# A change to a kernel

A Trainium2 kernel in raw Bass. Each change is traced through the code before it is run; then its result is given, and at the end why.

## The inputs

From the reference program:

~~~python
D_MODEL = 1024
BATCH = 1
SEQ = 512
DEPTH = 2
A_HEADS = 4
A_DK = 128
A_DV = 128
A_KD = A_HEADS * A_DK
A_WIDTH = A_HEADS * A_DV
A_CHUNK = 64
B_Q_HEADS = 8
B_KV_HEADS = 2
B_HEAD_DIM = 64
B_WIDTH = B_Q_HEADS * B_HEAD_DIM
B_KV_WIDTH = B_KV_HEADS * B_HEAD_DIM
WINDOW = 128
ROPE_DIM = B_HEAD_DIM // 4
ROPE_THETA = 500000.0
AB_IN_WIDTH = 2 * A_KD + 2 * A_WIDTH + B_WIDTH + 2 * B_KV_WIDTH
AB_OUT_WIDTH = A_WIDTH + B_WIDTH
POOL_WINDOWS = (2, 4, 8, 16)
POOL_GROUPS = 4
POOL_GROUP = D_MODEL // POOL_GROUPS
D_FF = 2816
CONV_WIDTH = 3
N_EVEN = (DEPTH + 1) // 2
N_ODD = DEPTH // 2
ALPHA = (2.0 * DEPTH) ** 0.25
BETA = (8.0 * DEPTH) ** -0.25
LN_EPS = 1e-5
RMS_EPS = 1e-6
F32 = jnp.float32
CTX_LEN = 256
GRID_W = 64
N_EVEN_2 = (DEPTH + 1) // 2
N_ODD_2 = DEPTH // 2
N_MOD = 6
EPS = 1e-6
MIX_WIDTH = D_MODEL
FOURIER_WIDTH = MIX_WIDTH // 2
FOURIER_GROUPS = 4
FOURIER_GROUP_DIM = FOURIER_WIDTH // FOURIER_GROUPS
GLA_HEADS = 4
GLA_DV = GLA_VAL_WIDTH // GLA_HEADS
def setup_inputs(seed=0):
    out = dict(first_inputs(seed))
    for name, value in second_inputs(seed + 1).items():
        if name != "x":
            out[name + "_2"] = value
    return out
def setup_inputs(seed=0):
    import zlib
    import numpy as np
    out = dict(_drawn_inputs(seed))
    spreads = {}
    factors = {'hgrn_norm_g': 8.0,
     'attn_sinks': 8.0,
     'pool_scale': 8.0,
     'ffn_conv_b': 8.0,
     'g_norm_mix_2': 3.739,
     'g_norm_ffn_2': 3.175,
     'g_norm_final_2': 2.723,
     'g_gla_out_2': 7.183,
     'g_q_2': 8.0,
     'g_k_2': 8.0,
     'b_ffn_conv_2': 3.739}
    for name, (base, spread) in spreads.items():
        noise = np.random.default_rng([zlib.crc32(name.encode()), seed]).standard_normal(out[name].shape)
        drawn = base * np.exp(spread * noise) if base else spread * noise
        out[name] = __import__('jax').numpy.asarray(drawn.astype(out[name].dtype))
    for name, factor in factors.items():
        out[name] = (out[name] * factor).astype(out[name].dtype)
    return out
~~~

## The kernel

This version passes the check below. Parts that the changes do not touch are left out, as marked.

~~~python
from contextlib import ExitStack
import itertools
import numpy as np
import concourse.bass as bass
from concourse import mybir
F32 = mybir.dt.float32
F32R = mybir.dt.float32r
I32 = mybir.dt.int32
U8 = mybir.dt.uint8
ALU = mybir.AluOpType
ACT = mybir.ActivationFunctionType
AX = mybir.AxisListType
# ... lines 13 to 38 left out
PORTIONS = ((0, 8), (8, 16), (16, 22))
# ... lines 40 to 50 left out
def _order():
# ... lines 52 to 66 left out
    for n, (first, end) in enumerate(PORTIONS):
        run(("up", 1, 0, n), "up10", 2 * first, 2 * (end - first))
        run(("down", 1, 0, n), f"down10_{n}", 0, KD, end - first)
# ... lines 70 to 97 left out
def bank_release(g):
    before = g - 4 if in_four(g) else buffer_before(g)
    return () if before is None or before < 0 else (RELEASE[before],)
# ... lines 101 to 118 left out
    def seen(self, name, key=None):
        return self.sem(name), self.table[name, key] if self.table else 1
# ... lines 121 to 133 left out
        self.tick, self.seen, self.made = signals.tick, signals.seen, signals.made
# ... lines 135 to 340 left out
def dve_add(k, g, f, tokens, gates):
    dve = k.nc.vector
    dve.wait_ge(*k.seen("product", g))
    for t0, tn, bank in segments(tokens):
        x = k.x[:, f, t0:t0 + tn]
        last = dve.scalar_tensor_tensor(x, k.ps[:, product_bank(g, bank), 0:tn], gates[bank], x, ALU.mult, ALU.add)
# ... lines 347 to 356 left out
def _spread(jobs, weights):
    slots, total, done, n, before = [], sum(weights), 0, 0, 0
    work = sum(len(j.vectors) for j in jobs)
    for w in weights:
        before += w
        first = n
        while n < len(jobs) and done + len(jobs[n].vectors) <= work * before / total + 1e-9:
            done += len(jobs[n].vectors)
# ... lines 365 to 389 left out
def dve_job(k, jobs, n):
# ... lines 391 to 395 left out
    if len(job.vectors) == 2:
        if n >= 2:
            dve.wait_ge(*k.seen("mods", jobs[n - 2].key))
        dve.tensor_tensor_reduce(k.m_term[n % 2][:, :], w, k.c_act[:, 1, :], 1.0, bias, ALU.mult, ALU.add, column(1)
# ... lines 400 to 404 left out
    dve.tensor_tensor_reduce(w, w, vector, 1.0, bias, ALU.mult, ALU.add, column(last)).then_inc(*k.tick("mods", job.key))
# ... lines 406 to 470 left out
def dve_shift(k, f):
    dve = k.nc.vector
    dve.wait_ge(*k.seen("shift_summed", f))
    dve.tensor_tensor(k.mod(0, 0, 0, f), shift_sum(k, f), k.col("ada_b", f), ALU.add).then_inc(*k.tick("mods", START[2 * f + 1].key))
def dve_start(k):
    dve = k.nc.vector
    dve.wait_ge(*k.seen("small", "first"))
    for name in ("ada_b", "mod_b"):
        scales = k.col(name, 0, 2 * NMOD).rearrange("p (l m f) -> p l m f", l=2, m=6)[:, :, 1::3, :]
        last = dve.tensor_scalar(scales, scales, 1.0, None, ALU.add)
# ... lines 481 to 648 left out
def dve_table(k, i):
# ... lines 650 to 657 left out
    dve.tensor_scalar(turns, ang, float(1.0 / TWO_PI), quarter, ALU.mult, ALU.add).then_inc(*step(0))
    dve.wait_ge(*k.seen("table_dve", (i, 0)))
    dve.tensor_scalar(turns, turns, 12582912.0, -12582912.0, ALU.add, ALU.add).then_inc(*step(1))
    src = ang
    for n, part in enumerate((6.28125, 0.0019350051879882812, 3.0199159819e-07)):
        dve.wait_ge(*k.seen("table_dve", (i, 1 + n)))
        dve.scalar_tensor_tensor(dst, turns, -part, src, ALU.mult, ALU.add).then_inc(*step(2 + n))
        src = dst
    dve.wait_ge(*k.seen("table_dve", (i, 4)))
    dve.tensor_scalar(dst, dst, quarter * TWO_PI, 3.1415925, ALU.add, ALU.min).then_inc(*step(5))
# ... lines 668 to 736 left out
def pe_scores(k, label, i, lhs, rhs, units, steps, some=(0, 1, 2)):
    pe, wide, groups = k.nc.tensor, is_wide(steps, i), score_groups(steps, i, len(units))
    before = i - 1 if i else None
    for g, (first, second, n) in enumerate(groups):
# ... lines 741 to 744 left out
        elif before is not None and is_wide(steps, before) and wide:
            pe.wait_ge(*k.seen("att", (label, before, g if g + 2 >= len(groups) else g + 2)))
        elif before is not None:
            pe.wait_ge(*k.seen("att", (label, before, len(score_groups(steps, before, len(units))) - 1 if wide or is_wide(steps, before) else g)))
# ... lines 749 to 913 left out
def dve_hg_gates(k, step):
# ... lines 915 to 921 left out
    elif step == 1:
# ... lines 923 to 929 left out
        dve.tensor_scalar(one_less, raw, -1.0, 1.0, ALU.mult, ALU.add).then_inc(*k.tick("hg_lb", 4))
    else:
# ... lines 932 to 935 left out
        for h in range(4):
            at = slice(h * LAT, (h + 1) * LAT)
            dve.tensor_scalar(kk[:, at], kk[:, at], one_less[:, h:h + 1], None, ALU.mult)
            last = dve.tensor_scalar(f[:, at], f[:, at], one_less[:, h:h + 1], raw[:, h:h + 1], ALU.mult, ALU.add)
        last.then_inc(*k.tick("hg_k"))
def dve_hg_logs(k):
# ... lines 942 to 945 left out
    for h in range(4):
        at = slice(h * LAT, (h + 1) * LAT)
        last = dve.tensor_tensor_scan(b[:, at], k.mean[:, :], f[:, at], 0.0, ALU.mult, ALU.add)
# ... lines 949 to 977 left out
def dve_hg_states(k):
# ... lines 979 to 982 left out
    for c in range(1, NC - 1):
        dve.wait_ge(*k.seen("state_add", ("h", c)))
        dve.wait_ge(*k.seen("state", ("h", c)))
        for h in range(H):
            last = dve.scalar_tensor_tensor(state[:, h, c + 1, :], state[:, h, c, :], k.mean[:, h * NC + c:h * NC + c + 1],
                                            k.ps[:, state_bank(c), h * P:(h + 1) * P], ALU.mult, ALU.add)
# ... lines 989 to 1016 left out
def dve_wa_rope(k, j):
# ... lines 1018 to 1025 left out
    dve.tensor_tensor(x, x, k.turned1, ALU.add).then_inc(*k.tick("roped", (j, "sum")))
# ... lines 1027 to 1154 left out
def dve_wa_maxima(k, n):
# ... lines 1156 to 1160 left out
    for heads, banks in pieces:
        got = k.ps[:, banks, :].rearrange("p b (i k) -> p (b i) k", k=nk)
        last = dve.scalar_tensor_tensor(sn[:, heads, :], got, 64 ** -0.5, mask.to_broadcast([P, heads.stop - heads.start, nk]), ALU.mult, ALU.add)
# ... lines 1164 to 1171 left out
def dve_wa_probs(k, n):
# ... lines 1173 to 1175 left out
    dve.tensor_tensor(rs, rs, es, ALU.add).then_inc(*k.tick("wa_dve", (n, 4)))
# ... lines 1177 to 1201 left out
def dve_sum_x(k, st, f):
# ... lines 1203 to 1208 left out
    dve.tensor_tensor(total, st_value(k, st, 0)[0] if f == 1 else total, x, ALU.add).then_inc(*k.tick("sum_x", (st, f)))
def dve_sum_squares(k, st, f):
# ... lines 1211 to 1216 left out
    dve.tensor_tensor(squares, st_value(k, st, 0)[1] if f == 1 else squares, q, ALU.add).then_inc(*k.tick("summing", (st, f)))
# ... lines 1218 to 1286 left out
def dve_residual(k, base, tokens, gates, st, slots=None, x_ready=None, ahead=0):
    for n in range(KD + 1):
        if n == 1 and x_ready:
            k.nc.vector.wait_ge(*k.seen(*x_ready))
        if n:
            dve_add(k, base + n - 1, n - 1, tokens, gates(n - 1))
# ... lines 1293 to 1308 left out
def act_norm(k, which, split=None):
# ... lines 1310 to 1339 left out
def dve_coefficients1(k, layer, m, which, mods):
# ... lines 1341 to 1352 left out
    dve.tensor_tensor(b, b, shift, ALU.add).then_inc(*k.tick("coef", (which, 1)))
def dve_norm(k, which, split=None):
# ... lines 1355 to 1451 left out
def dve_ffn(k, block, layer, tokens, gates, x_ready, st, coefficients, aside=None):
    for half in range(2):
# ... lines 1454 to 1465 left out
        if half:
            coefficients()
            dve_residual(k, base, tokens, gates, st, slots)
        for n in range(0 if half else KD):
# ... lines 1470 to 1474 left out
            if n:
                dve_add(k, base + n - 1, n - 1, tokens, gates(n - 1))
            for j in slots[n] if slots else ():
                dve_job(k, FFN_JOBS, j)
        if not half:
            dve_add(k, base + KD - 1, KD - 1, tokens, gates(KD - 1))
def dve_up(k, block, layer, half, tokens, n):
    dve, f, g, j, part = k.nc.vector, k.ffns[block, layer], BASE["up", block, layer, half] + n, n // 2, n % 2
    skip, key = TALL - tokens, (block, layer, half, j)
    if part == 0 or block == 1:
        taps, _ = ffn_taps(k, block, layer, half, j, part)
        dve.wait_ge(*k.seen("centre", g))
        for i, (d, w) in enumerate(taps[1:]):
            if i:
                dve.wait_ge(*k.seen("tap", g))
            for t0, tn, bank in segments(tokens):
                lo, hi = max(d, 0), tn + min(d, 0)
                o = f["conv"][part][:, t0 - skip + lo:t0 - skip + hi]
                last = dve.scalar_tensor_tensor(o, k.ps[:, product_bank(g, bank), lo - d:hi - d], w, o, ALU.mult, ALU.add)
# ... lines 1494 to 1515 left out
def pool_scaled(k):
    pool = k.nc.gpsimd
    for f in range(KD):
        x = k.x[:, f, LATS]
        pool.wait_ge(*k.seen("modulated", (("ln", 1), f)))
        pool.tensor_scalar(x, x, k.coef[:, 2, 1, f:f + 1], k.coef[:, 3, 1, f:f + 1], ALU.mult, ALU.add).then_inc(*k.tick("pool_scaled", f))
# ... lines 1522 to 1541 left out
    last.then_inc(*k.tick("product", tile))
# ... lines 1543 to 1640 left out
def dve_pool_add(k, f):
# ... lines 1642 to 1644 left out
    dve.scalar_tensor_tensor(x, k.ps[:, pooled_bank(f), :], k.pgate[:, f:f + 1], x, ALU.mult, ALU.add).then_inc(*k.tick(*pool_added(f)))
# ... lines 1646 to 1737 left out
def dve_coefficients2(k, i, layer, m, which, segs=(0, 1)):
# ... lines 1739 to 1767 left out
def dve_rms_low(k, i, tokens, f, banks):
# ... lines 1769 to 1772 left out
    for t0, tn, bank in segments(tokens):
        if bank in banks:
            ts = slice(t0, t0 + tn)
            dve.wait_ge(*k.seen("h_hi", rms_part(i, f, bank)))
            dve.scalar_tensor_tensor(k.h_lo[:, f, ts], u[:, ts], k.coef[:, 1, bank, f:f + 1], k.h_hi[:, f, ts].bitcast(F32), ALU.add, ALU.subtract
# ... lines 1778 to 1804 left out
def dve_context(k, n):
    dve, total = k.nc.vector, k.sum1[:, 1, CONTEXT]
    if n == 2 or 4 <= n < 2 + KD:
# ... lines 1808 to 1811 left out
        dve.tensor_tensor(total, k.tmp[0][:, CONTEXT] if f == 1 else total, k.tmp[f % 2][:, CONTEXT], ALU.add).then_inc(*k.tick("context_sum", f))
# ... lines 1813 to 1931 left out
def dve_fo_fold(k, g):
# ... lines 1933 to 1938 left out
    for n, (t0, tn, _) in enumerate(FOLDED):
# ... lines 1940 to 1942 left out
        last = dve.scalar_tensor_tensor(left, left, 2.0, u[:, t0 + tn - 1:t0 + half:-1], ALU.mult, ALU.add)
# ... lines 1944 to 2098 left out
def dve_gl_gates(k, d):
# ... lines 2100 to 2106 left out
    for f in range(2):
        at = slice(f * TALL, (f + 1) * TALL)
        last = dve.tensor_tensor_scan(e[:, at], k.rstd[:, :], loga[:, at], 0.0, ALU.mult, ALU.add)
# ... lines 2110 to 2113 left out
    else:
        dve.tensor_tensor(e, e, loga, ALU.subtract).then_inc(*k.tick("gl_back", 0))
        dve.wait_ge(*k.seen("gl_back", 0))
        dve.tensor_tensor(k.gends[:, 1, :].unsqueeze(2), n3(e)[:, :, CHUNK - 1:CHUNK], n3(loga)[:, :, CHUNK - 1:CHUNK], ALU.add
# ... lines 2118 to 2183 left out
def pe_gl_states(k, h0):
    pe, (e0, e1), state = k.nc.tensor, gl_views(k)[2], gl_views(k)[4]
# ... lines 2186 to 2191 left out
    for h, c, d in adds:
        rows = slice((h % 2) * 64, (h % 2) * 64 + 64)
        last = pe.matmul(gl_mixed(k, h)[:, c * P:(c + 1) * P], state[rows, d, f * NC2 + c, :],
                         (e0, e1)[d][rows, f * TALL + c * CHUNK:f * TALL + (c + 1) * CHUNK], start=False, stop=(h, c, d) in ends.values())
# ... lines 2196 to 2216 left out
def act_gl_decays(k):
    act, (e0, e1), s16, steps = k.nc.scalar, gl_views(k)[2], 1.0 / 16.0, len(GL_STEPS)
# ... lines 2219 to 2221 left out
    act.activation(gl_decayed_keys(k, 1), e1, ACT.Exp, scale=s16).then_inc(*k.tick("kd_decay", ("g", 1)))
# ... lines 2223 to 2226 left out
    act.activation(e1, e1, ACT.Exp, scale=s16).then_inc(*k.tick("q_decay", ("g", 1)))
# ... lines 2228 to 2266 left out
def dve_gl_first(k):
    dve, (_, kk, (e0, e1), doubled, _) = k.nc.vector, gl_views(k)
# ... lines 2269 to 2274 left out
def dve_gl_args(k, level):
    dve, (e0, e1), half = k.nc.vector, gl_views(k)[2], 1 << level
    keys, queries, b0, b1 = (runs(a, 2 * half) for a in (*gl_pair(k, level), e0, e1))
    left, right = slice(0, half), slice(half, 2 * half)
    mid0, mid1 = (part(b, slice(m, m + 1)).to_broadcast([*keys.shape[:-1], half]) for b, m in ((b0, half - 1), (b1, half)))
    dve.tensor_tensor(part(keys, left), mid0, part(b0, left), ALU.subtract)
    dve.tensor_tensor(part(queries, right), part(b0, right), mid0, ALU.subtract)
    dve.tensor_tensor(part(keys, right), part(b1, right), mid1, ALU.subtract)
    dve.tensor_tensor(part(queries, left), mid1, part(b1, left), ALU.subtract).then_inc(*k.tick("decay_arg", ("g", level)))
def dve_gl_level(k, i, copies_first):
    dve = k.nc.vector
    if i == 0:
        dve.wait_ge(*k.seen("zeroed", "g"))
    if copies_first:
        dve_scores(k, "g", i, k.gatt, k.gmasks, 24, GL_STEPS, (0, 1))
    if i < len(GL_STEPS):
        dve_gl_decayed(k, i)
    if not copies_first:
        dve_scores(k, "g", i, k.gatt, k.gmasks, 24, GL_STEPS, (0, 1))
def dve_gl_decayed(k, level):
    dve, (q, kk, _, _, _) = k.nc.vector, gl_views(k)
    keys, queries = gl_pair(k, level)
    dve.wait_ge(*k.seen("decay", ("g", level)))
    dve.tensor_tensor(keys, keys, kk, ALU.mult)
    dve.tensor_tensor(queries, queries, q, ALU.mult).then_inc(*k.tick("decayed", ("g", level)))
def dve_gl_rest(k, i):
    dve_scores(k, "g", i, k.gatt, k.gmasks, 24, GL_STEPS, (2,))
    if i + 1 < len(GL_STEPS):
        dve_gl_args(k, i + 1)
def dve_gl_decays(k):
    dve, (q, kk, (e0, e1), _, _), steps = k.nc.vector, gl_views(k), len(GL_STEPS)
    v3 = lambda a: a.rearrange("p (n c) -> p n c", c=CHUNK)
    wide = lambda a: a.unsqueeze(2).to_broadcast([P, 2 * NC2, CHUNK])
    kd0, kd1 = (gl_decayed_keys(k, d) for d in range(2))
    dve.wait_ge(*k.seen("kd_decay", ("g", 1)))
    dve.tensor_tensor(kd1, kd1, kk, ALU.mult).then_inc(*k.tick("kd", ("g", 1)))
    dve.tensor_tensor(v3(kd0), wide(k.gends[:, 0, :]), v3(e0), ALU.subtract).then_inc(*k.tick("kd_arg", "g"))
    dve.tensor_tensor(v3(e1), wide(k.gends[:, 1, :]), v3(e1), ALU.subtract).then_inc(*k.tick("q_arg"))
    dve.wait_ge(*k.seen("kd_decay", ("g", 0)))
    dve.tensor_tensor(kd0, kd0, kk, ALU.mult).then_inc(*k.tick("kd", ("g", 0)))
    dve.wait_ge(*k.seen("q_decay", ("g", 0)))
    dve.tensor_tensor(e0, e0, q, ALU.mult)
    dve.wait_ge(*k.seen("q_decay", ("g", 1)))
    dve.tensor_tensor(e1, e1, q, ALU.mult).then_inc(*k.tick("q_decayed", "g"))
def dve_gla(k):
    dve = k.nc.vector
    dve.wait_ge(*k.seen("q_decayed", "g"))
    dve.wait_ge(*k.seen("end_decay", "g"))
    dve_gl_states(k, 1)
    dve_fo_low(k, 0)
    dve_fo_low(k, 1)
    dve_gl_states(k, 0)
    dve_fo_low(k, 2)
    dve_fo_low(k, 3)
    dve_split(k, BASE["out2"] + 1)
    for h in range(4):
        o = gl_head(k, h)
        dve.wait_ge(*k.seen("root", ("g", h)))
        dve.scalar_tensor_tensor(o, o, k.col("ggla", h), gl_roots(k), ALU.mult, ALU.mult).then_inc(*k.tick("normed", ("g", h)))
        dve.wait_ge(*k.seen("normed", ("g", h)))
        dve.wait_ge(*k.seen("gl_silu", min(h, 1)))
        dve.tensor_tensor(o, o, k.silu(h), ALU.mult).then_inc(*k.tick("value", ("gla", 4 + h)))
        if h:
            dve_low(k, "gla", 4 + h - 1, slice(0, TALL), gl_head(k, h - 1))
    dve_low(k, "gla", 7, slice(0, TALL), gl_head(k, 3))
def dve_gl_states(k, d):
    dve, state = k.nc.vector, gl_views(k)[4]
    for n in range(NC2 - 1):
        c, nxt, (bank, half) = GL_ORDER[d][n], GL_ORDER[d][n + 1], gl_add_place(d, n)
        dve.wait_ge(*k.seen("state_add", ("g", d, min(n | 1, NC2 - 2))))
        if n:
            dve.wait_ge(*k.seen("state", ("g", d, n)))
        for f in range(2):
            new, add = state[:, d, f * NC2 + nxt, :], k.ps[:, bank, half * 256 + f * P:half * 256 + (f + 1) * P]
            if n:
                at = f * NC2 + c
                last = dve.scalar_tensor_tensor(new, state[:, d, at, :], k.gexp[:, d, at:at + 1], add, ALU.mult, ALU.add)
            else:
                last = dve.tensor_copy(new, add)
        last.then_inc(*k.tick("state", ("g", d, n + 1)))
EARLY, LATE = slice(0, HALF_T), slice(HALF_T, TALL)
# ... lines 2356 to 2362 stand in the diff
    return end - first
def product_of(q):
    p, m = divmod(q, len(PRODUCTS))
    return p, {2: 3, 3: 2}.get(m, m) if p == 0 else m
def fold_product(n, q):
    down = BASE["down", 1, 0, n]
    return ("product", {STEPS - 3: down + KD - 2, STEPS - 1: down + KD - 1}.get(q, ("fold", n, q)))
def slot_free(n, q):
    down = BASE["down", 1, 0, n]
    before = [i for i in range(q) if SLOT_OF[i] == SLOT_OF[q]]
    if before:
        return fold_product(n, before[-1])
    return "product", down - 2 if SLOT_OF[q] < 3 else down - 1
def fold_bank(p, role):
    return {"A": (4, 0), "E": (5, 1), "B": (6, 7)}[role][p % 2]
def row_tile(k, n, p, row):
    g = BASE["down", 1, 0, n] + 2 * p + row
    if row and p % 2:
        return k.w_other, "loaded1", g
    return k.w_raw[g % 2], f"w_load{g % 2}", g
def quad(k, n, p, name):
    row, column, width = int(name[1]) - 1, int(name[2]) - 1, count_of(n) // 2 * P
    return row_tile(k, n, p, row)[0][:, column * width:(column + 1) * width]
def row_loaded(k, n, p, row):
    _, name, g = row_tile(k, n, p, row)
    return k.seen(name, g)
def added(n, p, what):
    down = BASE["down", 1, 0, n]
    return ("taken", {"e2": down + 2 * p, "a4": down + 2 * p + 1}.get(what, ("fold", n, p, what)))
ADDED = ("a1", "e1", "a2", "b", "a3", "e2", "a4")
def sp_row(k, n, p, row):
    sp, down = k.nc.sync, BASE["down", 1, 0, n]
    tile, name, g = row_tile(k, n, p, row)
    if row == 0 and p == 0:
        sp.wait_ge(*k.seen("w_lo", down - 2))
    elif row == 0:
        sp.wait_ge(*k.seen("folded", ("S4", n, p - 1)))
        sp.wait_ge(*k.seen("w_lo", ("fold", n, 7 * (p - 1) + (3 if p > 1 else 2))))
    elif p == 0:
        sp.wait_ge(*k.seen("w_lo", down - 1))
    elif p == 1:
        sp.wait_ge(*k.seen("gated", down - 1))
    else:
        sp.wait_ge(*k.seen("w_lo", ("fold", n, 7 * (p - 2) + 6)))
    kt = count_of(n)
    sp.dma_start(tile[:, 0:kt * P], k.ins[f"down10_{n}"][2 * p + row, :, :]).then_inc(*k.tick(name, g, 16))
def sp_after_fold(k, n, i):
    g = BASE["down", 1, 0, n] + KD + i
    sp, (name, tile, kt) = k.nc.sync, ORDER[g]
    if i == 0:
        sp.wait_ge(*k.seen("folded", ("S4", n, 3)))
        sp.wait_ge(*k.seen("w_lo", ("fold", n, 24)))
    else:
        sp.wait_ge(*k.seen("w_lo", ("fold", n, 20)))
    sp.dma_start(k.w_raw[g % 2][:, 0:kt * P], k.ins[name][tile, :, :]).then_inc(*k.tick(f"w_load{g % 2}", g, 16))
def sp_fold(k):
    for n in range(len(PORTIONS)):
        up = BASE["up", 1, 0, n]
        for t in range(2 if n else 3, 2 * count_of(n)):
            sp_fetch(k, up + t)
        for p, row in ((0, 0), (0, 1), (1, 1), (1, 0), (2, 1), (2, 0), (3, 1), (3, 0)):
            sp_row(k, n, p, row)
        for i in range(2):
            sp_after_fold(k, n, i)
    sp_fetch(k, QKV + 2)
def pe_fold_product(k, n, q, part=None, first=True, last=True):
    pe, pairs, (p, m) = k.nc.tensor, count_of(n) // 2, product_of(q)
    _, operand, role = PRODUCTS[m]
    down = BASE["down", 1, 0, n]
    if first:
        pe.wait_ge(*k.seen("w_lo", ("fold", n, q)))
        if m == 0 and p >= 2:
            pe.wait_ge(*k.seen(*added(n, p - 2, "a4")))
        if m == 0 and p == 1:
            pe.wait_ge(*k.seen("taken", down - 1))
        if m in (2, 4, 5, 6):
            pe.wait_ge(*k.seen(*added(n, p, {2: "a1", 4: "a2", 5: "e1", 6: "a3"}[m])))
    o = OPERANDS.index(operand)
    wh, wl = k.slot_hi[SLOT_OF[q]], k.slot_lo[SLOT_OF[q]]
    for i in range(pairs) if part is None else part:
        if p == 0 and i == pairs - 1:
            pe.wait_ge(*k.seen("g_lo", (1, 0, PORTIONS[n][1] - 1 - (operand in ("B11", "T1")), operand if operand[0] == "T" else "B")))
        th, tl = k.comb_hi[i][:, o, :], k.comb_lo[i][:, o, :]
        ah, al = wh[:, i * P:(i + 1) * P], wl[:, i * P:(i + 1) * P]
        for turn, (a, b) in enumerate(((ah, th), (ah, tl), (al, th))):
            op = pe.matmul(k.ps[:, fold_bank(p, role), 0:HALF_T], a, b, start=m in (0, 1, 3) and i == 0 and turn == 0,
                           stop=i == pairs - 1 and turn == 2, skip_group_check=True)
    if last:
        op.then_inc(*k.tick(*fold_product(n, q)))
def pe_fold(k):
    for n in range(len(PORTIONS)):
        up, pairs = BASE["up", 1, 0, n], count_of(n) // 2
        if n == 0:
            pe_pair(k, up, TALL, k.h_hi, k.h_lo, rms_parts(1), apart=True)
        for t in range(0 if n else 2, 2 * count_of(n)):
            pe_product(k, up + t, TALL, k.h_hi, k.h_lo)
        early, late = range(pairs - 1), range(pairs - 1, pairs)
        pe_fold_product(k, n, 0)
        pe_fold_product(k, n, 1)
        pe_fold_product(k, n, 2, early, last=False)
        pe_fold_product(k, n, 3, early, last=False)
        pe_fold_product(k, n, 3, late, first=False)
        pe_fold_product(k, n, 2, late, first=False)
        for q in range(4, STEPS):
            pe_fold_product(k, n, q)
    pe_sums(k, ("rms", 2))
def act_weights_high(k, n, q):
    act, (p, m), slot, width = k.nc.scalar, product_of(q), SLOT_OF[q], count_of(n) // 2 * P
    name = PRODUCTS[m][0]
    if name[0] == "A":
        act.wait_ge(*row_loaded(k, n, p, int(name[1]) - 1))
        value = quad(k, n, p, name)
    else:
        act.wait_ge(*k.seen("folded", (name, n, p)))
        value = k.second_sum[:, 0:width] if name == "S2" else k.slot_sum[slot][:, 0:width]
    if name[0] == "A" or name == "S2":
        act.wait_ge(*k.seen(*slot_free(n, q)))
    act.activation(k.slot_hi[slot][:, 0:width], value, ACT.Copy).then_inc(*k.tick("w_hi", ("fold", n, q)))
def dve_weights_sum(k, n, p, name):
    dve, width, down = k.nc.vector, count_of(n) // 2 * P, BASE["down", 1, 0, n]
    m = {"S1": 1, "S2": 2, "S3": 4, "S4": 5}[name]
    q = 7 * p + ({2: 3}.get(m, m) if p == 0 else m)
    lo = k.slot_sum[SLOT_OF[q]][:, 0:width]
    a11, a12, a21, a22 = (quad(k, n, p, a) for a in ("A11", "A12", "A21", "A22"))
    second = k.second_sum[:, 0:width]
# ... lines 2488 to 2499 stand in the diff
    elif name == "S3":
        op = dve.tensor_tensor(lo, a11, a21, ALU.subtract)
    else:
        dve.wait_ge(*k.seen("folded", ("S2", n, p)))
        op = dve.tensor_tensor(lo, a12, second, ALU.subtract)
    op.then_inc(*k.tick("folded", (name, n, p)))
def dve_weights_low(k, n, q):
    dve, (p, m), slot, width = k.nc.vector, product_of(q), SLOT_OF[q], count_of(n) // 2 * P
    name, low = PRODUCTS[m][0], k.slot_lo[SLOT_OF[q]][:, 0:width]
    value = quad(k, n, p, name) if name[0] == "A" else k.second_sum[:, 0:width] if name == "S2" else k.slot_sum[slot][:, 0:width]
    dve.wait_ge(*k.seen("w_hi", ("fold", n, q)))
    dve.tensor_tensor(low, value, k.slot_hi[slot][:, 0:width].bitcast(F32), ALU.subtract).then_inc(*k.tick("w_lo", ("fold", n, q)))
def dve_partial(k, n, q, gates):
    dve, (p, m) = k.nc.vector, product_of(q)
    tile = 2 * p + (m in (1, 4, 6))
    tokens = ((0, CTX, 0), (CTX, HALF_T, 1)) if m in (0, 3, 6) else ((HALF_T, TALL, 1),)
    base = 0 if m in (0, 3, 6) else HALF_T
    dve.wait_ge(*k.seen(*fold_product(n, q)))
    for t0, t1, seg in tokens:
        x = k.x[:, tile, t0:t1]
        op = dve.scalar_tensor_tensor(x, k.ps[:, fold_bank(p, PRODUCTS[m][2]), t0 - base:t1 - base], gates(tile)[seg], x, ALU.mult, ALU.add)
    op.then_inc(*k.tick(*added(n, p, ADDED[m])))
def act_up10(k, n, t):
    act, g, part, last = k.nc.scalar, BASE["up", 1, 0, n] + t, t % 2, PORTIONS[n][0]
    j = last + t // 2
    taps, bias = ffn_taps(k, 1, 0, 0, j, part)
    act.wait_ge(*k.seen("product", g))
    if t >= 2:
        act.wait_ge(*k.seen("gated", g - 1 - part))
    elif n:
        act.wait_ge(*k.seen("w_lo", ("fold", n - 1, STEPS - 1)))
    for t0, tn, bank in segments(TALL):
        op = act.activation(k.conv10[part][:, t0:t0 + tn], k.ps[:, product_bank(g, bank), 0:tn], ACT.Identity, scale=taps[0][1], bias=bias)
    op.then_inc(*k.tick("centre", g))
    if part == 0:
        u = k.conv10[0][:, :]
        act.wait_ge(*k.seen("taken", g))
        act.activation(u, u, ACT.Silu).then_inc(*k.tick("silu", g))
def gated_key(n, j):
    return "gated", BASE["up", 1, 0, n] + 2 * (j - PORTIONS[n][0]) + 1
def comb(k, n, j, first, last):
    i = (j - PORTIONS[n][0]) // 2
    flat = lambda c: c[i][:, first:last + 1, :].rearrange("p o t -> p (o t)")
    return flat(k.comb_hi), flat(k.comb_lo)
def g_value(k, j, what):
    return {"B": k.g10[1][:, :] if j % 2 else k.g10[0][:, EARLY], "T1": k.turn1[:, :], "T2": k.turn1[:, :],
            "T3": k.g10[0][:, LATE], "T4": k.turn4[:, :]}[what]
def g_place(k, n, j, what):
    if what == "B":
        return comb(k, n, j, 2, 3) if j % 2 else comb(k, n, j, 0, 0)
    o = OPERANDS.index(what)
    return comb(k, n, j, o, o)
def act_g_high(k, n, j, what):
    act = k.nc.scalar
    act.wait_ge(*(k.seen(*gated_key(n, j)) if what == "B" else k.seen("folded", (what, n, j))))
    if n and j == PORTIONS[n][0] and what == "B":
        act.wait_ge(*k.seen(*fold_product(n - 1, STEPS - 1)))
    act.activation(g_place(k, n, j, what)[0], g_value(k, j, what), ACT.Copy).then_inc(*k.tick("g_hi", (1, 0, j, what)))
def dve_g_low(k, n, j, what):
    dve = k.nc.vector
    high, low = g_place(k, n, j, what)
    dve.wait_ge(*k.seen("g_hi", (1, 0, j, what)))
    dve.tensor_tensor(low, g_value(k, j, what), high.bitcast(F32), ALU.subtract).then_inc(*k.tick("g_lo", (1, 0, j, what)))
def dve_turned(k, n, j, what):
    dve, even, odd, turn1, turn4 = k.nc.vector, k.g10[0], k.g10[1], k.turn1[:, :], k.turn4[:, :]
    dve.wait_ge(*(k.seen("folded", ("T2", n, j)) if what == "T4" else k.seen(*gated_key(n, j))))
    if what == "T1":
        op = dve.tensor_tensor(turn1, even[:, LATE], even[:, EARLY], ALU.subtract)
    elif what == "T2":
        op = dve.tensor_tensor(turn1, odd[:, LATE], turn1, ALU.subtract)
    elif what == "T3":
        op = dve.tensor_tensor(even[:, LATE], odd[:, LATE], even[:, LATE], ALU.subtract)
    else:
        op = dve.tensor_tensor(turn4, odd[:, EARLY], turn1, ALU.subtract)
    op.then_inc(*k.tick("folded", (what, n, j)))
def dve_taps10(k, n, t):
    dve, g, part = k.nc.vector, BASE["up", 1, 0, n] + t, t % 2
    taps, _ = ffn_taps(k, 1, 0, 0, PORTIONS[n][0] + t // 2, part)
    dve.wait_ge(*k.seen("centre", g))
    for i, (d, w) in enumerate(taps[1:]):
        if i:
            dve.wait_ge(*k.seen("tap", g))
        for t0, tn, bank in segments(TALL):
            lo, hi = max(d, 0), tn + min(d, 0)
            o = k.conv10[part][:, t0 + lo:t0 + hi]
            op = dve.scalar_tensor_tensor(o, k.ps[:, product_bank(g, bank), lo - d:hi - d], w, o, ALU.mult, ALU.add)
        op.then_inc(*k.tick("taken" if i else "tap", g))
def dve_gated10(k, n, j):
    dve, g = k.nc.vector, gated_key(n, j)[1]
    dve.wait_ge(*k.seen("silu", g - 1))
    dve.wait_ge(*k.seen("taken", g))
    dve.tensor_tensor(k.g10[j % 2][:, :], k.conv10[0][:, :], k.conv10[1][:, :], ALU.mult).then_inc(*k.tick("gated", g))
def g_parts(j):
    return ("B", "T2", "T3", "T4") if j % 2 else ("B", "T1")
def act_fold(k):
    for n in range(len(PORTIONS)):
        up, tiles10, end, rms = BASE["up", 1, 0, n], 2 * count_of(n), PORTIONS[n][1], n == len(PORTIONS) - 1
        for t in range(tiles10):
            if t == tiles10 - 1:
                for q in range(3):
                    act_weights_high(k, n, q)
            elif n or t:
                act_split(k, up + t + 1)
            if t:
                act_up10(k, n, t - 1)
            if t and t % 2 == 0:
                for what in g_parts(PORTIONS[n][0] + t // 2 - 1):
# ... lines 2607 to 2617 stand in the diff
        act_split(k, BASE["down", 1, 0, n] + KD)
    down = BASE["down", 1, 0, len(PORTIONS) - 1]
    act_square(k, ("rms", 2), KD - 2, down)
    act_square(k, ("rms", 2), KD - 1, down)
    act_split(k, QKV + 1)
def dve_fold(k):
    gates = gates2(k, 0, 5)
    for n in range(len(PORTIONS)):
        up, tiles10, end, rms = BASE["up", 1, 0, n], 2 * count_of(n), PORTIONS[n][1], n == len(PORTIONS) - 1
        for t in range(tiles10):
            if t == tiles10 - 1:
                dve_weights_sum(k, n, 0, "S1")
                for q in range(3):
                    dve_weights_low(k, n, q)
            elif n or t:
                dve_split(k, up + t + 1)
            if t:
                dve_taps10(k, n, t - 1)
            if t and t % 2 == 0:
                dve_g(k, n, PORTIONS[n][0] + t // 2 - 1)
        dve_weights_sum(k, n, 0, "S3")
        dve_weights_sum(k, n, 0, "S2")
        dve_taps10(k, n, tiles10 - 1)
        dve_gated10(k, n, end - 1)
        dve_partial(k, n, 0, gates)
        dve_weights_low(k, n, 3)
# ... lines 2644 to 2675 stand in the diff
def dve_g(k, n, j):
    dve_gated10(k, n, j)
    for what in g_parts(j)[1:]:
        dve_turned(k, n, j, what)
    for what in g_parts(j):
        dve_g_low(k, n, j, what)
def pe_out2(k):
    ready = [("h_lo", ("fourier", c)) for c in range(4)] + [("h_lo", ("gla", c)) for c in range(4, KD)]
    pe_residual(k, BASE["out2"], TALL, k.h_hi, k.h_lo, ready, ("rms", 1), paired=True)
NS, HEADS = TALL // P, 8
HALF, HALF_P = TALL // 2, P // 2
QKV = BASE["qkv"]
PERIODS = HEADS + 2
PARTS = [range(0, 3), range(3, 5), range(0), range(5, 8)]
QUERY_BANK, SUM_BANK = 3, 1
def steps_of(p):
    return [4 * (p - 2) + t for t in range(NT)] if p >= 2 else []
def sp_attention(k):
    sp = k.nc.sync
    sp.wait_ge(*k.seen("taken", QKV - 1))
    sp.dma_start(k.acos[:, :], k.ins["cos2"]).then_inc(*k.tick("load", "cos2", 16))
    sp.dma_start(k.asin[:, :], k.ins["sin2"]).then_inc(*k.tick("load", "sin2", 16))
    for i in range(12):
        sp_fetch(k, QKV + i + 3)
        if i == 1:
            for j in range(2):
                sp_swap_key(k, j)
        if 4 <= i:
            sp_swap_query(k, i - 4)
    sp_tiles(k, BASE["attout"], KD)
def sp_swap_key(k, j):
    sp = k.nc.sync
    sp.wait_ge(*k.seen("kept", QKV + j))
    for half in range(2):
        to, of = (slice(HALF_P * h, HALF_P * (h + 1)) for h in (half, 1 - half))
        sp.dma_start(k.k_turn[to, j, :], k.k_raw[of, j, LATS]).then_inc(*k.tick("swap", ("key", j, half), 16))
def sp_swap_query(k, p):
    sp = k.nc.sync
    sp.wait_ge(*k.seen("kept", QKV + 4 + p))
    sp.wait_ge(*k.seen("roped", ("q", p - 1, "sum") if p else ("k", 1, "sum")))
    for half in range(2):
        to, of = (slice(HALF_P * h, HALF_P * (h + 1)) for h in (half, 1 - half))
        sp.dma_start(k.aturn[to, :], k.q_raw[p % 2][of, :]).then_inc(*k.tick("swap", (p, half), 16))
def pe_attention(k):
    pe = k.nc.tensor
    pe_pair(k, QKV, TALL, k.h_hi, k.h_lo, rms_parts(2), apart=True)
    pe_product(k, QKV + 2, TALL, k.h_hi, k.h_lo)
    pe_key_sums(k, 0)
    pe_product(k, QKV + 3, TALL, k.h_hi, k.h_lo)
    pe_key_sums(k, 1)
    pe_values(k, 0)
    pe_query(k, 0, range(KD))
    pe_values(k, 1)
    pe_query_sum(k, 0)
    pe_query(k, 1, range(KD))
    for p in range(2, PERIODS):
        for t, s in enumerate(steps_of(p)):
            if p < HEADS and t != 1:
                pe_query(k, p, PARTS[t])
            if p >= HEADS and t != 2:
                c = 3 * (p - HEADS) + min(t, 2)
                pe_attout_part(k, 0, range(c, c + 1))
            pe_score(k, s)
            if t == 2 and p >= 3:
                pe_mix(k, p - 3)
            if s >= 2:
                pe_probs(k, s - 2)
            if t == 0 and p <= HEADS:
                pe_query_sum(k, p - 1)
            if t == 1 and p < HEADS:
                pe_query(k, p, PARTS[t])
    pe_attout_part(k, 1, range(3))
    pe_probs(k, 4 * HEADS - 2)
    pe_attout_part(k, 1, range(3, 4))
    pe_probs(k, 4 * HEADS - 1)
    pe_attout_part(k, 1, range(4, 5))
    pe_mix(k, HEADS - 1)
    pe_attout_part(k, 1, range(5, 6))
    for c in (6, 7):
        for n in range(2):
# ... lines 2756 to 3036 left out
def dve_rope(k, key, x, other, gain):
# ... lines 3038 to 3044 left out
    dve.tensor_tensor(x, x, other, ALU.add).then_inc(*k.tick("roped", (*key, "sum")))
# ... lines 3046 to 3203 left out
def build(nc, ins, out, table):
    with ExitStack() as ctx:
        k = Kernel(nc, ctx, ins, out, table)
        k.turns = set()
# ... lines 3208 to 3267 left out
def layout(inputs):
# ... lines 3269 to 3297 left out
    for name, up, down in (("0", g["ffn_w_up"], g["ffn_w_down"]), ("1", g["w_ffn_up_2"], g["w_ffn_down_2"])):
        for layer in range(2):
            t = tiles(up[layer])
            a[f"up{name}{layer}"] = t.reshape(2, FT, P, D).transpose(1, 0, 2, 3).reshape(2 * FT, P, D)
            if name == "1" and layer == 0:
                for n, (first, end) in enumerate(PORTIONS):
                    rows = down[0].reshape(FT, P, D)
                    rows = np.concatenate([rows[first:end:2], rows[first + 1:end:2]])
                    a[f"down10_{n}"] = tiles(rows.reshape((end - first) * P, D))
# ... lines 3307 to 3329 left out
~~~

## The check

Each version is built for the chip and then run in the instruction-level simulator with its race detector on. The run must end, and the outputs must be finite and agree with the reference within bounds. A version can fail by a data race, a semaphore race, a deadlock, NaN or inf, wrong values, a read of memory that it has not written, or a refusal by the build. The simulator fills memory that was never written with NaN and refuses most reads of bytes that still belong to an earlier tile. The race detector takes semaphore waits and drains, with what follows from them, as order. Queue order serves between TensorE's matmuls and transposes, except in the row-tile case below; on another engine it does not order a compute instruction's write after an earlier compute instruction's read, whatever the distance. It also counts as data races, when nothing orders them, two engines on one PSUM bank and 32-partition quadrant, reads included; two matmuls from different row tiles of one tiling mode into one bank and quadrant; and two Pool instructions in which different Q7 cores both read or both write the same 16 partitions, the cores being counted from each operand's start partition. A wait on an engine's compute instruction covers its earlier compute instructions. Most reads of SBUF or PSUM bytes last written under another tensor's name are refused, padding included.

## Change 1, to the kernel above

~~~diff
--- before.py
+++ after.py
@@ -2356,7 +2356,7 @@
 PRODUCTS = (("A11", "B11", "A"), ("S1", "T1", "E"), ("S2", "T2", "A"), ("A12", "B21", "B"), ("S3", "T3", "A"), ("S4", "B22", "E"), ("A22", "T4", "A"))
 OPERANDS = ("B11", "T1", "B21", "B22", "T2", "T3", "T4")
 STEPS = len(PRODUCTS) * KD // 2
-SLOT_OF = [0, 1, 2, 3, 4] * 5 + [0, 3, 4]
+SLOT_OF = [0, 1, 2, 3, 4] * 4 + [0, 1, 3, 4, 2, 0, 3, 4]
 LEAD = 4
 def count_of(n):
     first, end = PORTIONS[n]
@@ -2488,12 +2488,12 @@
     if name != "S2":
         dve.wait_ge(*k.seen(*slot_free(n, q)))
     if name == "S1":
-        for row in range(2):
-            dve.wait_ge(*row_loaded(k, n, p, row))
+        dve.wait_ge(*row_loaded(k, n, p, 1))
         op = dve.tensor_tensor(lo, a21, a22, ALU.add)
     elif name == "S2":
         dve.wait_ge(*k.seen("folded", ("S1" if p else "S3", n, p)))
         if p:
+            dve.wait_ge(*row_loaded(k, n, p, 0))
             op = dve.tensor_tensor(second, k.slot_sum[SLOT_OF[7 * p + 1]][:, 0:width], a11, ALU.subtract)
         else:
             op = dve.tensor_tensor(second, a22, k.slot_sum[SLOT_OF[4]][:, 0:width], ALU.subtract)
@@ -2607,11 +2607,15 @@
                     act_g_high(k, n, PORTIONS[n][0] + t // 2 - 1, what)
         act_up10(k, n, tiles10 - 1)
         act_weights_high(k, n, 3)
-        for what in g_parts(end - 1):
+        for what in ("B", "T2"):
+            act_g_high(k, n, end - 1, what)
+        act_weights_high(k, n, 4)
+        act_weights_high(k, n, 5)
+        for what in ("T3", "T4"):
             act_g_high(k, n, end - 1, what)
         if rms:
             act_tables(k)
-        for q in range(4, STEPS):
+        for q in range(6, STEPS):
             act_weights_high(k, n, q)
             if rms and q >= 10 and q % 7 in (3, 4):
                 act_square(k, ("rms", 2), 2 * (q // 7) - 2 + (q % 7 == 4), BASE["down", 1, 0, n])
@@ -2644,32 +2648,47 @@
         dve_turned(k, n, end - 1, "T2")
         dve_g_low(k, n, end - 1, "B")
         dve_g_low(k, n, end - 1, "T2")
+        dve_weights_sum(k, n, 0, "S4")
         dve_turned(k, n, end - 1, "T3")
-        dve_turned(k, n, end - 1, "T4")
+        dve_partial(k, n, 3, gates)
         dve_weights_low(k, n, 4)
         dve_g_low(k, n, end - 1, "T3")
-        dve_partial(k, n, 3, gates)
         dve_partial(k, n, 1, gates)
+        dve_turned(k, n, end - 1, "T4")
+        dve_weights_low(k, n, 5)
+        dve_partial(k, n, 4, gates)
         dve_g_low(k, n, end - 1, "T4")
+        dve_weights_low(k, n, 6)
+        dve_partial(k, n, 2, gates)
+        dve_weights_sum(k, n, 1, "S1")
+        dve_weights_low(k, n, 7)
+        dve_weights_sum(k, n, 1, "S2")
+        dve_partial(k, n, 5, gates)
+        dve_weights_low(k, n, 8)
         if rms:
             dve_coefficients2(k, 2, 1, 0, "gmix")
-        dve_weights_sum(k, n, 0, "S4")
-        for q in range(5, STEPS + LEAD):
-            before = q - LEAD
-            if before not in (1, 3):
-                dve_partial(k, n, before, gates)
+        done = set(range(6))
+        for q in range(9, STEPS + LEAD):
+            for before in range(q - LEAD + 1):
+                if before not in done:
+                    dve_partial(k, n, before, gates)
+                    done.add(before)
             p, m = divmod(q + 1, 7)
-            if q + 1 < STEPS and PRODUCTS[m][0] in ("S1", "S3", "S4") and q + 1 > 5:
+            sum_next = q + 1 < STEPS and PRODUCTS[m][0] in ("S1", "S3", "S4")
+            near = sum_next and SLOT_OF[q + 1] in SLOT_OF[q - 3:q]
+            if sum_next and not near:
                 dve_weights_sum(k, n, p, PRODUCTS[m][0])
             if q < STEPS:
-                if q % 7 == 0:
-                    dve_weights_low(k, n, q)
-                    dve_weights_sum(k, n, p, "S2")
-                else:
-                    dve_weights_low(k, n, q)
-            if rms and q >= 11 and q % 7 in (4, 5):
+                dve_weights_low(k, n, q)
+            if near:
+                dve_partial(k, n, q - LEAD + 1, gates)
+                done.add(q - LEAD + 1)
+                dve_weights_sum(k, n, p, PRODUCTS[m][0])
+            if q % 7 == 0 and q < STEPS:
+                dve_weights_sum(k, n, p, "S2")
+            if rms and 11 <= q < STEPS and q % 7 in (4, 5):
                 dve_sum_squares(k, ("rms", 2), 2 * (q // 7) - 2 + (q % 7 == 5))
-            if q == STEPS:
+            if q == STEPS + 1:
                 dve_split(k, BASE["down", 1, 0, n] + KD)
         if rms:
             dve_sum_squares(k, ("rms", 2), KD - 2)
~~~

### Trace

1. The diff in order.
 - `SLOT_OF`: the last eight entries become 0,1,3,4,2,0,3,4. This touches `slot_hi`, `slot_lo`, `slot_sum` and the products named by `slot_free`.
 - `dve_weights_sum`: S1 waits only for row 1. S2 with p>0 gains the wait for row 0.
 - `act_fold`: `w_hi` 4 and 5 move between g_high T2 and g_high T3. The tail loop starts at 6.
 - `dve_fold`, straight part: S4 is summed early, and partials 3, 1, 4, 2, 5 and lows 4 to 8 are written out. This touches `x`, banks 4 to 7, `turn4`, `second_sum` and the slots.
 - `dve_fold`, loop: starts at 9, with a `done` set, a `near` order, and `dve_split` at STEPS+1.

2. Slots. STEPS = 7*8//2 = 28, and 20+8 = 28 entries. The new tail is q20=0, 21=1, 22=3, 23=4, 24=2, 25=0, 26=3, 27=4. The predecessors are 20←15, 21←16, 22←18, 23←19, 24←17, 25←20, 26←22, 27←23. Slots 0 to 4 all exist, and `slot_sum` was already used for each (q5, q1, q12, q8, q4). Every predecessor is smaller, so no slot waits for a later product.

3. Rows. S1 is `a21 + a22`, both in row 1, so the row 1 wait is enough. S2 for p=1 reads a11, in row 0, after `row_loaded(k, n, p, 0)`. S1 for p=0 reads only row 1. Low 0 reads A11 of row 0 after `w_hi` 0, for which ACT waits on row 0. The lighter wait covers every read.

4. Can the S sums lose an operand? The p=1 order is S1, low 7, S2, low 8. If `slot_sum` shares bytes with `slot_lo` (that declaration is left out), S2 still reads slot 3 before low 8 writes it. S2 overwrites `second_sum`, which sum S4 read. Sum S4 ticks `folded`, ACT waits on that for `w_hi` 5, and DVE waits on `w_hi` 5 before S2. That closes it.

5. Is there a cycle among DVE, PE and ACT at the start?
 - Partial 3 needs product 3, which needs low 3, a1 and g_lo T2. All are earlier on DVE.
 - ACT reaches `w_hi` 4 after g_high T2, and `w_hi` 5 needs only the S4 sum, which DVE issues before either low.
 - Partial 4 needs product 4: `w_lo` 4, a2 (partial 3) and g_lo T3, all issued earlier.
 - Partial 5 needs product 5: `w_lo` 5 and e1 (partial 1), both earlier.
 - Row (1,0) waits on S4 and `w_lo` 2, both given before low 7.
 
 The prologue makes progress.

6. The loop. At q=9, `before` reaches 5 and all of those are done. At q=10 partial 6 runs. At q=21, SLOT_OF[22]=3 is in SLOT_OF[18:21]=[3,4,0], so low 21, partial 18, S1, S2 follow; S1 waits for product 18, whose weights are long ready. At q=25, SLOT_OF[26]=3 is in [3,4,2], so partial 22 runs and then the S4 sum. At q=31 the range reaches 27. Every partial 0 to 27 runs once.

7. Which partials share bytes of `x`? Here q2 is m=3 and q3 is m=2. In `dve_partial`, `tile = 2 * p + (m in (1, 4, 6))`, and tokens are HALF_T to TALL unless m is 0, 3 or 6. For p=0:
 - q0 and q2 both update tile 0, first half.
 - q3 and q5 both update tile 0, second half.
 - q1 and q4 both update tile 1, HALF_T to TALL.
 
 Each instruction reads and rewrites `x` in place. The check does not order a DVE write after an earlier DVE read by queue position, and the Trainium skill's VectorE page says that the DRAIN does not make same-engine read-after-write safe. Each pair therefore needs a semaphore path.

8. Pair q0 and q2: partial 2 waits for product 2. PE finishes it (`late`) after `pe_fold_product(k, n, 3, early...)`, whose m=2 waits on a1, that is partial 0. Ordered. Pair q3 and q5: product 5 waits on e1, ticked by partial 1, which follows partial 3 on DVE. Ordered.

9. Pair q1 and q4: is partial 1 observed by anything that DVE waits on before partial 4? The new run is `partial 1`, `turned T4`, `weights_low 5`, `partial 4`.
 - T4 waits on `folded` T2, ticked before partial 1.
 - Low 5 waits on `w_hi` 5. ACT's wait there is `folded` S4, and S4 is now summed before T3, earlier than partial 1. ACT's preceding waits are S3, T2 and gated, earlier still. `slot_free` is not waited on for S4 in `act_weights_high`.
 - Partial 4 waits on product 4. PE's waits for m=4 are `w_lo` 4, a2 (`{2: "a1", 4: "a2", 5: "e1", 6: "a3"}`) and g_lo T3. All three are ticked before partial 1.
 - e1 is awaited only by product 5, which follows product 4 on PE.
 
 No path leads from partial 1's completion to partial 4.

10. Was this ordered before? Formerly S4 was summed after partial 1. ACT's `w_hi` 5 waited on that, and low 5 waited on `w_hi` 5 long before partial 4, so the chain existed. Moving the S4 sum ahead of partial 1 removes it. Partial 4 has also moved close behind.

11. Other pairs. For p≥1, partial 8 and partial 11 lie three iterations apart, with lows between them whose sums were issued after partial 8. For PSUM, product 6 waits on a3 (partial 4), product 5 on e1, and bank 4 of p=2 on a4, which follows b and e2 on DVE. Those hold.

12. Weighing. The slots, row waits and progress trace cleanly. The one fault is the in-place update of `x[:, 1, HALF_T:TALL]` by partials 1 and 4 with no semaphore path, in every portion n. It is a property of the wait graph, so it is met on every schedule, in the first portion. The forecast is a data race report.

Verdict before the run: it fails with a data race (chance of passing: 8 in 100).

### Result

The version failed with a data race.

~~~text
RaceCondition: Single-core race (core 0)
READ(x_49) without proper synchronization with prior op WRITE(x_49) which is DVE instruction #1637, but this READ is only synchronized with DVE instructions through #1636.
Prior Instruction I-21179 : DVE TensorScalarPtr wait:S[product]>=201 out=[dt.float32@x_49_set+1152:[[6144, 128], [1, 384]]] in=[dt.float32@ps_set+2560:[[4096, 128], [1, 384]], dt.float32@mods2_64_set+83:[[192, 128], [2, 1]], dt.float32@x_49_set+1152:[[6144, 128], [1, 384]]] op0=AluOpType.mult reverse0=False op1=AluOpType.add reverse1=False apply_transpose=False is_tensor_scalar_addr=False is_scalar_tensor_tensor=True is_tensor_tensor_scan=False negate_second_output=False  update:S[taken]++1
Current Instruction I-21185 : DVE TensorScalarPtr wait:S[product]>=204 out=[dt.float32@x_49_set+1152:[[6144, 128], [1, 384]]] in=[dt.float32@ps_set+2048:[[4096, 128], [1, 384]], dt.float32@mods2_64_set+83:[[192, 128], [2, 1]], dt.float32@x_49_set+1152:[[6144, 128], [1, 384]]] op0=AluOpType.mult reverse0=False op1=AluOpType.add reverse1=False apply_transpose=False is_tensor_scalar_addr=False is_scalar_tensor_tensor=True is_tensor_tensor_scan=False negate_second_output=False  update:S[taken]++1
~~~

## Trying a fix

Step 9 found it: write #1637 is partial 1 (bank 5, ps+2560), the unordered read is partial 4 (bank 4, ps+2048), both at x+1152 = 768+384. Partial 4 needs a DVE wait on e1; this keeps the new order. Later p already have a2 after e1.

~~~diff
--- before.py
+++ after.py
@@ -2516,4 +2516,6 @@
     base = 0 if m in (0, 3, 6) else HALF_T
     dve.wait_ge(*k.seen(*fold_product(n, q)))
+    if m == 4:
+        dve.wait_ge(*k.seen(*added(n, p, "e1")))
     for t0, t1, seg in tokens:
         x = k.x[:, tile, t0:t1]
~~~

Partial 1 ticks e1 on its last instruction and stands before partial 4 on DVE, so the wait is always met and orders the read and the write. DVE's later ticks of taken follow the wait. No bytes are added. The remaining risk is a fault that the first race hid, in the new slot tail or in left-out code such as the split after the fold; the printed waits there trace cleanly. Chance of passing: 88 in 100.

The patched version passed the check.

The pass confirms that the missing order between the two updates was the only fault the check had left to find. It does not show behaviour on a chip, where the patched version was not run. The patch cures the fault for the check. It makes partial 4 wait until partial 1 has completed; for later p, a2 already gave the order. Issuing partial 1 before partial 3 would let a2 cover it, untested.

## Why change 1 failed

The check decides it: it takes semaphore waits and drains as order, not the DVE queue. Before the change the S4 sum came after partial 1, ACT's `w_hi` 5 waited on that sum, and low 5 waited on `w_hi` 5, ahead of partial 4.

The Trainium skill's VectorE page says that one intervening DVE operation removes the stale reads it measured. Two stand here, so the chip is likely unharmed (not run).

On a chip. Only the checker objects to this; by the code and the pages no harm to the result on a chip follows (not run).

The trace in hindsight. Steps 9 and 10 decided it, and the passing run of the patched version bears them out.

Step 11 is false where it says "with lows between them whose sums were issued after partial 8". Lows 12, 13 and 14 lie between; 13 and 14 have no sum, and S4 of q=12 is summed at q=11, before partial 8 at q=12. The order for p≥1 comes from PE: product 11 waits on "a2", ticked by partial 9, which follows partial 8 on DVE.

Step 1 names one bank too many: the partials written out in the straight part are all of p=0, and `fold_bank` gives those banks 4, 5 and 6; bank 7 belongs to odd p. This does not touch the verdict.

The failing run did not settle the other pairs that the trace cleared; the check found no fault in them in the patched version. The declaration of `slot_sum` in step 4 is left out.

To carry over. When operations on an engine other than TensorE are reordered, retrace the path of semaphore waits or drains between each two accesses to the same bytes of which at least one writes, because moving an unrelated operation can remove the only path.
